# A change to a kernel

A Trainium2 kernel in Tile. Each change is traced through the code before it is run; then its result is given, and at the end why.

## The inputs

From the reference program:

~~~python
D_MODEL = 1024
BATCH = 1
SEQ = 256
DEPTH = 2
CHUNK = 64
Q_BLOCK = 128
NORM_EPS = 1e-6
MLA_HEADS = 8
MLA_Q_LORA = 512
MLA_KV_LORA = 256
MLA_NOPE = 128
MLA_ROPE = 64
MLA_V = 128
MLA_WIDTH = MLA_HEADS * MLA_V
ROPE_BASE = 10000.0
RWKV_HEAD = 64
RWKV_HEADS = D_MODEL // RWKV_HEAD
RWKV_WIDTH = RWKV_HEADS * RWKV_HEAD
RWKV_DECAY_LORA = 64
RWKV_AAA_LORA = 64
RWKV_SHIFT_COLS = 3 * RWKV_WIDTH + RWKV_DECAY_LORA + RWKV_AAA_LORA
RWKV_GN_EPS = 64e-5
GLA_HEADS = 4
GLA_KEY_WIDTH = D_MODEL // 2
GLA_WIDTH = D_MODEL
GLA_DK = GLA_KEY_WIDTH // GLA_HEADS
GLA_DV = GLA_WIDTH // GLA_HEADS
GLA_GATE_LORA = 16
GLA_GATE_NORM = 16.0
IN_SIZES = (
    MLA_Q_LORA, MLA_KV_LORA, MLA_ROPE, MLA_WIDTH,
    RWKV_SHIFT_COLS, RWKV_WIDTH,
    GLA_KEY_WIDTH, GLA_KEY_WIDTH, GLA_WIDTH, GLA_GATE_LORA, GLA_WIDTH,
    D_MODEL, D_MODEL, D_MODEL,
)
N_IN = sum(IN_SIZES)
kernel_name = "hybrid_mla_rwkv7_gla_stream_block"
_first_inputs = setup_inputs
~~~

The reference program's inputs, by name, type and shape:

~~~text
x: float32 [1, 256, 1024]
c: float32 [1, 1024]
positions: int32 [1, 256]
ada_w: float32 [2, 1024, 3072]
ada_b: float32 [2, 3072]
norm_pre: float32 [2, 1024]
norm_post: float32 [2, 1024]
w_in: float32 [2, 1024, 12240]
rwkv_mu: float32 [2, 3200]
mla_q_norm: float32 [2, 512]
mla_kv_norm: float32 [2, 256]
mla_w_uq: float32 [2, 512, 1536]
mla_w_ukv: float32 [2, 256, 2048]
mla_w_o: float32 [2, 1024, 1024]
rwkv_w0: float32 [2, 1024]
rwkv_w2: float32 [2, 64, 1024]
rwkv_a0: float32 [2, 1024]
rwkv_a2: float32 [2, 64, 1024]
rwkv_k_k: float32 [2, 1024]
rwkv_k_a: float32 [2, 1024]
rwkv_r_k: float32 [2, 16, 64]
rwkv_ln_w: float32 [2, 1024]
rwkv_ln_b: float32 [2, 1024]
rwkv_w_o: float32 [2, 1024, 1024]
gla_w2: float32 [2, 16, 512]
gla_b: float32 [2, 512]
gla_norm: float32 [2, 256]
gla_w_o: float32 [2, 1024, 1024]
w_out: float32 [2, 1024, 1024]
~~~

## The kernel

This version passes the check below. Parts that the changes do not touch are left out, as marked.

~~~python
import math
from contextlib import ExitStack
import numpy as np
import concourse.bass as bass
import concourse.tile as tile
from concourse import mybir
from concourse._compat import with_exitstack
F32 = mybir.dt.float32
BF16 = mybir.dt.bfloat16
F32R = mybir.dt.float32r
I32 = mybir.dt.int32
AF = mybir.ActivationFunctionType
ALU = mybir.AluOpType
AX = mybir.AxisListType
PSUM = bass.MemoryType.PSUM
DRAM = bass.MemoryType.DRAM
P = 128
T = 256
D = 1024
KD = 8
# ... lines 21 to 25 left out
GLA_SCALE = 128 ** -0.5
# ... lines 27 to 33 left out
S_GQ, S_GK, S_GV, S_GZ, S_GATE_C = 7, 9, 11, 15, 19
S_CQ, S_CKV, S_MZ, S_GATE_A, S_RZ, S_GATE_B = 29, 31, 32, 36, 40, 44
# ... lines 36 to 77 left out
):
    nc = tc.nc
    V, A, G, PE = nc.vector, nc.scalar, nc.gpsimd, nc.tensor
    const = ctx.enter_context(tc.tile_pool(name="const", bufs=1))
    wts = ctx.enter_context(tc.tile_pool(name="wts", bufs=2))
    lay = ctx.enter_context(tc.tile_pool(name="lay", bufs=1))
    skew = lay.tile([P, 48], F32, name="skew")
    dram = ctx.enter_context(tc.tile_pool(name="dram", bufs=2, space=DRAM))
    ps_d = ctx.enter_context(tc.tile_pool(name="ps_d", bufs=3, space=PSUM))
    ps_c = ctx.enter_context(tc.tile_pool(name="ps_c", bufs=2, space=PSUM))
    ps_m = ctx.enter_context(tc.tile_pool(name="ps_m", bufs=3, space=PSUM))
# ... lines 89 to 104 left out
    ident = cut(P)
    gmask = cut(128)
    amask = cut(P)
    halfsel = cut(2)
    sgn = cut(1)
    one_b = cut(1)
    ifreq = cut(1)
    eps6 = cut(1)
    gneps = cut(1)
# ... lines 114 to 116 left out
    def sums(ps, src, sel):
        for half in range(2):
            PE.matmul(ps[:, half], src[:, half * P:(half + 1) * P], sel, start=True, stop=True)
    def to_rows(pool, src, n, nm):
        hl = pool.tile([P, 2, 2, n], F32R, tag=f"hl{n}", name=f"hl{nm}", bufs=2)
        V.tensor_copy(hl[:, :, 0], src)
        V.tensor_sub(hl[:, :, 1], src, hl[:, :, 0].bitcast(F32))
        ps = ps_m.tile([2 * n, T], F32, tag="m", name=f"ptr{nm}")
        for half in range(2):
            PE.matmul(
                ps[:, half * P:(half + 1) * P], hl[:, half].rearrange("p a b -> p (a b)").bitcast(F32), ident,
                start=True, stop=True)
        rows = pool.tile([2 * n, T], F32R, tag=f"rows{n}", name=f"rows{nm}", bufs=2)
        A.copy(rows, ps)
        return rows
    def spread(ps, rows, j, sel):
        PE.matmul(ps, sel[:, j:j + 1].broadcast_to([sel.shape[0], P]), rows, start=True, stop=True)
    def spread2(ps, rows, j):
        PE.matmul(ps, pick8[:, j:j + 2].rearrange("p a b -> p (a b)"), rows, start=True, stop=True)
    G.memset(skew, 0.0)
    cosT = const.tile([P, T], F32, name="cosT")
    sinT = const.tile([P, T], F32, name="sinT")
    def rope_tables():
        with tc.tile_pool(name="rope", bufs=1, reuse_waits="tile") as rp:
# ... lines 141 to 181 left out
        L = Layer()
        L.par = const.tile([P, NPAR], F32, tag="par", name=f"par{l}", bufs=2)
        nc.sync.dma_start(L.par, par[l])
        L.mod = const.tile([P, 24], F32, tag="mod", name=f"mod{l}", bufs=2)
        L.der = const.tile([P, 25 + 8 + 8 + 8], F32, tag="der", name=f"der{l}", bufs=2)
        L.s1 = const.tile([P, 8], F32, tag="s1", name=f"s1_{l}", bufs=2)
        L.gcol = const.tile([P, 8], F32, tag="gcol", name=f"gcol{l}", bufs=2)
        L.p = lambda n, i=0, w=1: L.par[:, POFF[n] + i:POFF[n] + i + w]
        return L
    def derive(L):
        mu0 = POFF["mu_l"]
        G.tensor_scalar(L.der[:, 0:25], L.par[:, mu0:mu0 + 25], -1.0, 1.0, ALU.mult, ALU.add)
        G.tensor_scalar(L.der[:, 25:41], L.par[:, POFF["w0"]:POFF["w0"] + 16], 0.5, None, ALU.mult)
        G.tensor_scalar(L.der[:, 41:49], L.p("k_a", 0, 8), -1.0, 1.0, ALU.mult, ALU.add)
        L.omm = lambda n, i: L.der[:, POFF[n] - mu0 + i:POFF[n] - mu0 + i + 1]
# ... lines 197 to 202 stand in the diff
    since = [0]
    def interleave():
        since[0] += 1
        if pending and since[0] >= pending[0][0]:
            since[0] = 0
            pending.pop(0)[1]()
    def ada_part(L, l, slots, pool=None):
        for s in slots:
            for i in range(2):
                if pool is None:
# ... lines 213 to 220 left out
    def start(L, hl, firsts, order):
# ... lines 222 to 226 left out
        ss = ps_m.tile([P, 2, KD], F32, tag="m", name="ss0")
        for s in range(4):
            sq = pp.tile([P, 2, T], F32, tag="sq", name="sq0", bufs=2)
            A.activation(sq, xn[:, 2 * s:2 * s + 2], AF.Square)
            for i in range(2):
                sums(ss[:, :, 2 * s + i:2 * s + i + 1], sq[:, i], one_b)
        ri = rms_row(pp, ss, 1.0 / D, "0")
        for s in range(4):
            x2 = xn[:, 2 * s:2 * s + 2]
            V.tensor_mul(x2, x2, ri.unsqueeze(1).broadcast_to([P, 2, T]))
        slots, ks, left = [], [], {}
        def mm(w, ps, k):
            left[id(ps)] -= 1
# ... lines 240 to 246 stand in the diff
            if what == "a":
                k = len(ks)
                ada_part(L, 0, (k,), pp)
                ada_in(L, k, k + 1)
                hT = pp.tile([P, T], F32, tag="hT0", name="hT0", bufs=3)
                A.activation(hT, xn[:, k], AF.Identity, scale=L.s1[:, k:k + 1], bias=L.mod[:, k:k + 1])
                split(hhi[:, k], hlo[:, k], hT)
                ks.append(k)
                for w, ps in slots:
                    mm(w, ps, k)
            else:
                n, src, pool, tag = firsts[len(slots)]
# ... lines 259 to 269 left out
    def ada_in(L, k0=0, k1=8):
# ... lines 271 to 277 left out
    def weights(src, name, n=2048, pool=None, sub=None):
        out = []
        for c in range(0, n, CHUNK):
# ... lines 281 to 286 left out
            nc.sync.dma_start(wr, src[:, c:c + CHUNK])
            A.copy(hi, wr)
            (sub or V).tensor_sub(lo, wr, hi.bitcast(F32))
            out.append((hi, lo))
        return out
    def dense(ps, w, kt, i, act):
        ah, al = act
        at = i * kt * P
        hi, lo = w[at // CHUNK]
# ... lines 296 to 309 stand in the diff
    early, early_v = {}, {}
    def dense_pair(src, name, act, **how):
        if name in early:
            return early.pop(name)
        w = weights(src, name, **how)
        ps = ps_d.tile([P, 2, T], F32, tag="d", name=f"ps_{name}")
# ... lines 316 to 318 left out
    def split(hi, lo, src, scale=None):
        if scale is None:
            A.copy(hi, src)
# ... lines 322 to 325 left out
    def rms_row(pool, ss, inv, nm):
        r = pool.tile([P, 2, 1], F32, tag="rr", name=f"rr{nm}", bufs=2)
        V.tensor_reduce(r[:, :, 0], ss, AX.X, ALU.add)
        A.activation(r, r, AF.Sqrt, scale=inv, bias=eps6)
        V.reciprocal(r, r)
        rows = to_rows(pool, r, 1, nm)
        ps = ps_m.tile([P, T], F32, tag="m", name=f"ri{nm}")
# ... lines 333 to 352 left out
    def prenorm(L, hl, pp, xr, i):
# ... lines 354 to 357 left out
        for half in range(2):
# ... lines 359 to 362 left out
            for pr in range(2):
                for k in (2 * pr, 2 * pr + 1):
                    kk = half * 4 + k
# ... lines 366 to 369 left out
                ks = slice(half * 4 + 2 * pr, half * 4 + 2 * pr + 2)
                rows = slice(i * P, (i + 1) * P)
                split(hhi[:, ks, rows], hlo[:, ks, rows], hT[:, 2 * pr:2 * pr + 2])
    def shifted(L, dst, ps, name, i):
        A.activation(dst, ps, AF.Identity, scale=L.omm(name, i))
        V.scalar_tensor_tensor(dst[:, 1:T], ps[:, 0:T - 1], L.p(name, i), dst[:, 1:T], ALU.mult, ALU.add)
    def rw_prep(L, l, qp, h, sh):
        R = Layer()
        R.vs = rw.tile([P, 4, T], F32, tag="vs", name=f"vs{l}{qp}", bufs=2)
        R.AR = rw.tile([P, 4, 8, 2, 32], F32, tag="AR", name=f"AR{l}{qp}")
        R.BK = rw.tile([P, 4, 8, 2, 32], F32, tag="BK", name=f"BK{l}{qp}")
        R.GC = rw.tile([P, 4, 8], F32, tag="GC", name=f"GC{l}{qp}")
# ... lines 382 to 388 stand in the diff
            ks = rp.tile([P, 4, T], F32, name="ks")
            k2 = rp.tile([P, 4, T], F32, name="k2")
            rs = rp.tile([P, 4, T], F32, name="rs")
            G.memset(E1[:, :, :, 0:1], 1.0)
            for s in range(2):
                g2 = slice(2 * s, 2 * s + 2)
                pw = ps_m.tile([P, 2, T], F32, tag="m", name="pw")
                pa = ps_m.tile([P, 2, T], F32, tag="m", name="pa")
                tw = rp.tile([P, 2, T], F32, tag="t2", name="tw", bufs=3)
                ta = rp.tile([P, 2, T], F32, tag="t2", name="ta", bufs=3)
                for i in range(2):
                    c = slice((2 * s + i) * P, (2 * s + i + 1) * P)
                    PE.matmul(pw[:, i], lora[0:64, c], sh[0:64, :], start=True, stop=True)
                    PE.matmul(pa[:, i], lora[64:128, c], sh[64:128, :], start=True, stop=True)
                for i in range(2):
                    A.activation(tw[:, i], pw[:, i], AF.Tanh, scale=0.5, bias=L.hw0(qp * 4 + 2 * s + i))
                for i in range(2):
                    A.activation(ta[:, i], pa[:, i], AF.Tanh, scale=0.5, bias=L.ha0(qp * 4 + 2 * s + i))
                G.tensor_scalar(tw, tw, -0.5 * DECAY, -0.5 * DECAY, ALU.mult, ALU.add)
                cum = rp.tile([P, 2, T], F32, tag="t2", name="cum", bufs=3)
                for i in range(2):
                    V.tensor_tensor_scan(cum[:, i], m32, tw[:, i], 0.0, ALU.mult, ALU.add)
                A.activation(
                    E1[:, g2, :, 1:33].rearrange("p g c t -> p (g c) t"),
                    cum.rearrange("p g (c t) -> p (g c) t", t=32), AF.Exp)
                A.activation(E2[:, g2], cum, AF.Exp, scale=-1.0)
# ... lines 415 to 423 stand in the diff
                    g = 2 * s + i
                    j = qp * 4 + g
# ... lines 426 to 450 stand in the diff
                V.tensor_mul(k2[:, g2], k2[:, g2], bc)
                G.tensor_mul(av[:, g2], av[:, g2], k2[:, g2])
                def v3(ap):
                    return ap.rearrange("p g (c t) -> p (g c) t", t=32)
                e1 = E1[:, g2].rearrange("p g c t -> p (g c) t")
                ar = R.AR[:, g2].rearrange("p g c s t -> p (g c) s t")
                bk = R.BK[:, g2].rearrange("p g c s t -> p (g c) s t")
                V.scalar_tensor_tensor(ar[:, :, s], v3(k2[:, g2]), -1.0, e1[:, :, 0:32], ALU.mult, ALU.mult)
# ... lines 459 to 469 stand in the diff
    def rw_chain(L, l, qp, R, orw, rc):
        n = f"{l}{qp}"
        Gm = rc.tile([P, 8, 2, 2, 64], F32, name="Gm")
        for c4 in range(2):
            gr = [ps_c.tile([P, 4, 2, 64], F32, tag="c", name="gram") for _ in range(2)]
            for cc in range(4):
                ch = 4 * c4 + cc
                for gh in range(2):
                    for qi, g2 in ((0, 0), (0, 1), (1, 0), (1, 1)):
                        PE.matmul(
                            gr[qi][64 * g2:64 * g2 + 64, cc, gh],
# ... lines 481 to 490 left out
        for g2 in range(2):
# ... lines 492 to 496 left out
        Bb = rc.tile([P, 32, 32], F32, tag="s4", name="Bb", bufs=2)
# ... lines 498 to 501 left out
        Xb = rc.tile([P, 16, 32], F32, tag="s4", name="Xb", bufs=2)
# ... lines 503 to 516 left out
        Xs = rc.tile([P, 8, 2, 32], F32, name="Xs")
# ... lines 518 to 521 left out
        Y = rc.tile([P, 8, 2, 64], F32, tag="s4", name="Y", bufs=2)
        STs = [rc.tile([P, 4, 2, 64], F32, name=f"ST{i}") for i in range(2)]
        vals = [rc.tile([P, 2, 2, 2, 64], F32, name=f"vals{i}") for i in range(2)]
        for t in STs + vals:
            G.memset(t, 0.0)
        ST = None
        def rows(g2, x):
            return slice(64 * g2 + 32 * x, 64 * g2 + 32 * x + 32)
        def chan(qi):
            return slice(64 * qi, 64 * qi + 64)
        pairs = [(g2, gh) for g2 in range(2) for gh in range(2)]
        def by_token(ch):
            pt = ps_c.tile([P, 3, P], F32, tag="c", name="ptok")
            tk = None
            bks = rc.tile([P, 3 * P], F32, tag="bks", name="bks", bufs=1)
            bk, bv = bks[:, 0:2 * P], bks[:, 2 * P:3 * P]
            G.tensor_copy(bv.rearrange("p (g t) -> p g t", g=4), R.vs[:, :, 32 * ch:32 * ch + 32])
            PE.transpose(pt[:, 2], bv, ident)
            if ch < 7:
                G.tensor_mul(
                    bk.rearrange("p (g t) -> p g t", g=4), R.BK[:, :, ch].rearrange("p g s t -> p g (s t)"),
                    R.GC[:, :, ch:ch + 1].broadcast_to([P, 4, 64]))
                for gh in range(2):
                    PE.transpose(pt[:, gh], bk[:, gh * P:(gh + 1) * P], ident)
                tk = rc.tile([P, 2, P], F32, tag="tok", name="tok", bufs=2)
            for g2, gh in pairs:
                g = 2 * gh + g2
                A.copy(
                    vals[ch % 2][rows(g2, 1 - gh), :, gh, g2],
                    pt[32 * g:32 * g + 32, 2].rearrange("p (q v) -> p q v", q=2))
            if tk is not None:
# ... lines 553 to 663 stand in the diff
            else:
                V.scalar_tensor_tensor(tg, tg, 1.0, po, ALU.add, ALU.mult)
                (V if b == 2 and s == 3 else G).tensor_add(m, m, tg)
    def gla_gates(L, l, krgl, gp):
# ... lines 668 to 674 stand in the diff
            pg = ps_m.tile([P, 2, T], F32, tag="m", name="pg")
            for i in range(2):
                hd = 2 * s + i
                PE.matmul(pg[:, i], w2[64:80, hd * P:(hd + 1) * P], krgl[64:80, :], start=True, stop=True)
                A.activation(ab[:, hd], pg[:, i], AF.Abs, bias=L.p("gla_b", hd))
                V.tensor_scalar(mn[:, hd], pg[:, i], L.p("gla_b", hd), 0.0, ALU.add, ALU.min)
        A.activation(ab, ab, AF.Exp, scale=-1.0)
        A.activation(ab, ab, AF.Ln, bias=one_b)
        G.tensor_sub(mn, mn, ab)
        cum = big("cum")
        for hd in range(4):
            V.tensor_tensor_scan(cum[:, hd], m64, mn[:, hd], 0.0, ALU.mult, ALU.add)
        e1, e2, ke = big("e1"), big("e2"), big("ke")
        c4 = cum.rearrange("p h (c t) -> p (h c) t", t=64)
        A.activation(e1, cum, AF.Exp, scale=1.0 / 16)
        A.activation(e2, cum, AF.Exp, scale=-1.0 / 16)
        G.tensor_sub(
            ke.rearrange("p h (c t) -> p (h c) t", t=64),
            c4[:, :, 63:64].broadcast_to([P, 16, 64]), c4)
        A.activation(ke, ke, AF.Exp, scale=1.0 / 16)
# ... lines 695 to 701 stand in the diff
            return gp.tile([P, 2, T], F32, tag="g2", name=name, bufs=3)
        e1, e2, ke, el = gates
        qd = big("qd")
# ... lines 705 to 716 stand in the diff
        ks, qs = far[:, 0], far[:, 1]
        G.tensor_mul(ks[:, :, 0:64], kte[:, :, 0:64], el3[:, :, 1:2].broadcast_to([P, 4, 64]))
        G.tensor_copy(ks[:, :, 64:128], kte[:, :, 64:128])
        G.tensor_copy(qs[:, :, 0:64], qd[:, :, 128:192])
        G.tensor_mul(qs[:, :, 64:128], qd[:, :, 192:256], el3[:, :, 2:3].broadcast_to([P, 4, 64]))
        at = gp.tile([P, 2, 4, P], F32, tag="g4", name="at", bufs=6)
        for st in range(2):
            ts = slice(st * P, (st + 1) * P)
            pa = ps_m.tile([P, 4, P], F32, tag="m", name="pat")
            px = ps_m.tile([64, 4, 64], F32, tag="m", name="pax")
            for hd in range(4):
                PE.matmul(pa[:, hd], ki[:, hd, ts], qd[:, hd, ts], start=True, stop=True)
            for hd in range(4):
                PE.matmul(
                    px[:, hd], kte[:, hd, st * P:st * P + 64], qd[:, hd, st * P + 64:(st + 1) * P],
# ... lines 732 to 744 stand in the diff
            else:
                w = weights(win[l, S_GV + hd], f"gv{l}{hd}")
                ps = ps_d.tile([P, 2, T], F32, tag="d", name="ps_gv")
                for st in range(2):
# ... lines 749 to 754 stand in the diff
            V.tensor_copy(S, kv)
            po = ps_m.tile([P, 2, T], F32, tag="m", name="po")
            for dt in range(2):
                dc = slice(dt * P, (dt + 1) * P)
                PE.matmul(po[:, dt, 0:P], v[:, 0, dc], at[:, 0, hd], start=True, stop=True)
# ... lines 760 to 769 stand in the diff
        rn = to_rows(gp, rn, 4, f"g{l}")
        hi = [gp.tile([P, 4, T], F32R, tag="g4", name=f"ghi{i}", bufs=6) for i in range(2)]
        lo = [gp.tile([P, 4, T], F32R, tag="g4", name=f"glo{i}", bufs=6) for i in range(2)]
        for hd in range(4):
            o = og[hd // 2][:, 2 * (hd % 2):2 * (hd % 2) + 2]
            bc = ps_m.tile([P, T], F32, tag="m", name="gbc")
# ... lines 776 to 788 stand in the diff
                return mp.tile([P, 2, T], dt, tag=tag, name=name, bufs=slots[tag])
# ... lines 790 to 799 stand in the diff
            def compress(slot, npair, inv, gname, nm):
                cx, sqs = [], []
                ss = ps_m.tile([P, 2, npair], F32, tag="m", name=f"ss{nm}")
                for s in range(npair):
                    ps = dense_pair(win[l, slot + s], f"{nm}{l}{s}", h)
                    cx.append(pair("cx", "cx"))
# ... lines 806 to 812 stand in the diff
                for s in range(npair):
                    for i in range(2):
                        V.scalar_tensor_tensor(cx[s][:, i], cx[s][:, i], L.p(gname, 2 * s + i), ri, ALU.mult, ALU.mult)
                    if nm == "cq":
                        his.append(pair("cqhi", "cv", F32R))
                        los.append(pair("cqlo", "cv", F32R))
                    else:
                        parts = rw.tile([P, 2, 2, T], F32R, tag="vs", name=f"ckvp{l}", bufs=2)
                        his.append(parts[:, 0])
# ... lines 822 to 827 stand in the diff
            qn, qr, kn, vm = [], [], [], []
            for s in range(3):
                w = weights(uq[l, s], f"uq{l}{s}")
                for e in range(2):
                    ps = ps_d.tile([P, 2, T], F32, tag="d", name="ps_uq")
                    for i in range(2):
                        dense(ps[:, i], w, 4, 2 * e + i, cq)
                    if s < 2:
                        qt = pair("qn", "qk")
                        A.copy(qt, ps)
# ... lines 838 to 853 stand in the diff
                    ps = ps_d.tile([P, 2, T], F32, tag="d", name="ps_uk")
                    for i in range(2):
                        dense(ps[:, i], w, 2, 2 * e + i, ckv)
                    kn.append(pair("kn", "qk"))
                    A.copy(kn[-1], ps)
                w = weights(ukv[l, 2 * n + 1], f"uv{l}{n}", 1024)
                for st in range(2):
                    ps = ps_d.tile([P, 512], F32, tag="d", name="ps_uv")
                    dense_tok(ps, w, 2, 512, ckv, st)
                    t = pair("vm", "cv").rearrange("p a b -> p (a b)")
                    A.copy(t, ps)
                    vm.append(t)
# ... lines 866 to 871 stand in the diff
                blocks = [(scs[i][:, cols], i, slice(qt * P, (qt + 1) * P), slice(0, P * (qt + 1)))
                          for qt, cols in ((0, slice(0, P)), (1, slice(P, 384))) for i in range(2)]
                for two in (blocks[:2], blocks[2:]):
                    for o, i, qs, keys in two:
                        PE.matmul(o, qn[s][:, i, qs], kn[s][:, i, keys], start=True, stop=False)
                    for o, i, qs, keys in two:
                        g = slice(64 * i, 64 * i + 64)
                        PE.matmul(o, qr[s // 2][g, s % 2, qs], kr[g, keys], start=False, stop=True)
                for i in range(2):
                    hd = 2 * s + i
# ... lines 882 to 908 left out
                zs = zss[s]
# ... lines 910 to 914 left out
            oh = ((lambda k: his[k // 2][:, k % 2]), (lambda k: los[k // 2][:, k % 2]))
            filler(mp)
            project(mp, l, 1, S_GATE_A, h, oh, merged, "mz", 6, ahead=3)
    def rwkv_out(L, l, h, orw, pool):
        hi = rw.tile([P, KD, T], F32R, tag="AR", name=f"rhi{l}")
        lo = rw.tile([P, KD, T], F32R, tag="BK", name=f"rlo{l}")
        zss = [silu2(pool, win[l, S_RZ + s], f"rz{l}{s}", h, "mz", 6) for s in range(4)]
        for s in range(4):
            s2 = slice(2 * s, 2 * s + 2)
            zs = zss[s]
            V.tensor_mul(zs, zs, orw[:, s2])
            split(hi[:, s2], lo[:, s2], zs)
        return hi, lo
    def finish(L, Ln, l, h, merged, roh, fp):
# ... lines 929 to 953 left out
        for i in range(2):
# ... lines 955 to 963 left out
            if Ln is not None:
                nc.scalar.dma_start(xsrc[l + 1][i], xo[i])
                prenorm(Ln, hl, fp, xo[i], i)
                if i == 0:
                    early_v[l + 1] = rw.tile([P, 2, 2, T], F32, tag="vs", name=f"v{l + 1}", bufs=2)
                    evs = []
                    for hd in range(2):
                        w = weights(win[l + 1, S_GV + hd], f"gv{l + 1}{hd}")
                        evs.append((w, ps_d.tile([P, 2, T], F32, tag="d", name="ps_gv")))
# ... lines 973 to 977 left out
    L = load_params(0)
    hl = new_h(0)
    with tc.tile_pool(name="pre", bufs=1, side="right", reuse_waits="tile") as pp:
        ct = pp.tile([P, D], F32, tag="adaw", name="ct", bufs=6)
        A.activation(ct, cb, AF.Tanh, scale=0.5)
# ... lines 983 to 989 left out
    rw = ctx.enter_context(tc.tile_pool(name="rw", bufs=1))
    for l in range(DEPTH):
        h = parts_of(hl)
        derive(L)
        merged = lay.tile([P, KD, T], F32, tag="merged", name=f"merged{l}")
        sh = lay.tile([P, T], F32, tag="sh", name=f"sh{l}")
        krgl = lay.tile([P, T], F32, tag="krgl", name=f"krgl{l}")
        orw = rw.tile([P, KD, T], F32, tag="orw", name=f"orw{l}")
        ps = dense_pair(win[l, S_LORA], f"lora{l}", h)
        shifted(L, sh, ps[:, 0], "mu_l", 0)
        A.activation(sh[0:64], sh[0:64], AF.Tanh)
        A.copy(krgl[0:80], ps[0:80, 1])
        glap = ExitStack()
        gp = glap.enter_context(tc.tile_pool(name=f"gla{l}", bufs=1, side="right", reuse_waits="tile"))
        gates = gla_gates(L, l, krgl, gp)
# ... lines 1005 to 1011 stand in the diff
            if l + 1 < DEPTH:
# ... lines 1013 to 1025 stand in the diff
                interleave()
            hl = finish(L, Ln, l, h, merged, roh, fp)
        L = Ln
def _perm_r():
    idx = np.empty(1024, np.int64)
    for qp in range(2):
        for g in range(4):
            for qi in range(2):
                h = 4 * (2 * qp + qi) + g
                j = qp * 4 + g
                idx[j * 128 + 64 * qi:j * 128 + 64 * qi + 64] = h * 64 + np.arange(64)
    return idx
def _w_in_columns():
    r = _perm_r()
    nat = np.arange
    cq, ckv, kr, mz = 0, 512, 768, 832
    rr, rk, rv, wl, al, rz = 1856, 2880, 3904, 4928, 4992, 5056
    gq, gk, gv, gl, gz = 6080, 6592, 7104, 8128, 8144
# ... lines 1044 to 1063 left out
def _constants():
    p = np.arange(128)
    f = np.float32
    ident = np.eye(128, dtype=f)
# ... lines 1068 to 1080 left out
def _layout(inputs):
# ... lines 1082 to 1085 left out
    win = i["w_in"][:, :, np.maximum(cols, 0)]
# ... lines 1087 to 1091 left out
    wo = np.stack([i["gla_w_o"], i["mla_w_o"], i["rwkv_w_o"][:, r]], 1)
# ... lines 1093 to 1117 left out
def kernel(**inputs):
# ... lines 1119 to 1122 left out
    for name, a in _layout(inputs).items():
        a = np.ascontiguousarray(a)
        arrays[f"in_{name}_dram"] = a
        args.append(nc.dram_tensor(f"in_{name}_dram", a.shape, mybir.dt.from_np(a.dtype), kind="ExternalInput").ap())
    args.append(nc.dram_tensor("out_0_dram", (256, 1024), F32, kind="ExternalOutput").ap())
# ... lines 1128 to 1131 left out
~~~

## The check

Each version is built for the chip and then run in the instruction-level simulator with its race detector on. The run must end, and the outputs must be finite and agree with the reference within bounds. A version can fail by a data race, a semaphore race, a deadlock, NaN or inf, wrong values, a read of memory that it has not written, or a refusal by the build. The simulator fills memory that was never written with NaN and refuses most reads of bytes that still belong to an earlier tile. Tile gives a tile its slot at its first write; tiles of one tag take their slots in the order in which the code first writes them, while other ready work may be reordered; a deadlock over slots is found when the kernel is built. The race detector takes semaphore waits and drains, with what follows from them, as order. Queue order serves between TensorE's matmuls and transposes, except in the row-tile case below; on another engine it does not order a compute instruction's write after an earlier compute instruction's read, whatever the distance. It also counts as data races, when nothing orders them, two engines on one PSUM bank and 32-partition quadrant, reads included; two matmuls from different row tiles of one tiling mode into one bank and quadrant; and two Pool instructions in which different Q7 cores both read or both write the same 16 partitions, the cores being counted from each operand's start partition. A wait on an engine's compute instruction covers its earlier compute instructions. Most reads of SBUF or PSUM bytes last written under another tensor's name are refused, padding included.

## Change 1, to the kernel above

~~~diff
--- before.py
+++ after.py
@@ -197,6 +197,9 @@
         L.hw0 = lambda j: L.der[:, 25 + j:26 + j]
         L.ha0 = lambda j: L.der[:, 33 + j:34 + j]
         L.omka = lambda j: L.der[:, 41 + j:42 + j]
+    last = [None]
+    def behind():
+        return tc.issue_after(last[0].ins)
     pending = []
     def ada_later(every, steps):
         pending.extend((every, f) for f in steps)
@@ -240,7 +243,7 @@
             ws = slice(k * P, (k + 1) * P)
             for i, (hi, lo) in enumerate(w):
                 for j, (wt, at) in enumerate(((hi, hhi), (hi, hlo), (lo, hhi))):
-                    PE.matmul(
+                    last[0] = PE.matmul(
                         ps[:, i], wt[:, ws], at[:, k],
                         start=False, stop=i == 1 and j == 2 and left[id(ps)] == 0)
         for what in order:
@@ -296,14 +299,14 @@
         at %= CHUNK
         seq = [(w_, a_, k) for k in range(kt) for w_, a_ in ((hi, ah), (hi, al), (lo, ah))]
         for i, (wt, act, k) in enumerate(seq):
-            PE.matmul(
+            last[0] = PE.matmul(
                 ps, wt[:, at + k * P:at + (k + 1) * P], act(k), start=i == 0, stop=i == len(seq) - 1)
     def dense_tok(ps, w, kt, n, act, st):
         ah, al = act
         seq = [(j, a_, k) for k in range(kt) for j, a_ in ((0, ah), (0, al), (1, ah))]
         for i, (j, act, k) in enumerate(seq):
             wt = w[k * n // CHUNK][j]
-            PE.matmul(
+            last[0] = PE.matmul(
                 ps, act(k)[:, st * P:(st + 1) * P], wt[:, k * n % CHUNK:k * n % CHUNK + n],
                 start=i == 0, stop=i == len(seq) - 1,
             )
@@ -382,7 +385,7 @@
         n = f"{l}{qp}"
         with tc.tile_pool(name=f"rp{n}", bufs=1, side="right", reuse_waits="tile") as rp:
             lora = rp.tile([P, 512], F32, name="lora")
-            nc.sync.dma_start(lora, w2a2[l, :, qp * 512:(qp + 1) * 512])
+            nc.scalar.dma_start(lora, w2a2[l, :, qp * 512:(qp + 1) * 512])
             E1 = rp.tile([P, 4, 8, 33], F32, name="E1")
             E2 = rp.tile([P, 4, T], F32, name="E2")
             av = rp.tile([P, 4, T], F32, name="av")
@@ -415,9 +418,16 @@
                 G.tensor_scalar(av[:, g2], ta, 0.5, 0.5, ALU.mult, ALU.add)
             G.tensor_copy(R.GC, E1[:, :, :, 32])
             ssk = ps_m.tile([P, 2, 8], F32, tag="m", name="ssk")
+            def pair_sums(ps, src, s):
+                with behind():
+                    for i in range(2):
+                        g = 2 * s + i
+                        sums(ps[:, :, 2 * g:2 * g + 2], src[:, i], halfsel)
             for s in range(2):
                 g2 = slice(2 * s, 2 * s + 2)
                 ps = dense_pair(win[l, S_RK[qp] + s], f"rk{n}{s}", h)
+                if s:
+                    pair_sums(ssk, sq, 0)
                 kam = rp.tile([P, 2, T], F32, tag="t2", name="kam", bufs=3)
                 sq = rp.tile([P, 2, T], F32, tag="t2", name="sq", bufs=3)
                 for i in range(2):
@@ -426,25 +436,27 @@
                     shifted(L, ks[:, g], ps[:, i], "mu_k", j)
                     G.tensor_scalar(k2[:, g], ks[:, g], L.p("k_k", j), None, ALU.mult)
                     A.activation(sq[:, i], k2[:, g], AF.Square)
-                    sums(ssk[:, :, 2 * g:2 * g + 2], sq[:, i], halfsel)
                     G.tensor_scalar(kam[:, i], av[:, g], L.p("k_a", j), L.omka(j), ALU.mult, ALU.add)
                 V.tensor_mul(ks[:, g2], ks[:, g2], kam)
-            rn = rp.tile([P, 2, 8], F32, name="rn")
-            A.activation(rn, ssk, AF.Sqrt)
-            V.tensor_scalar_max(rn, rn, 1e-12)
-            V.reciprocal(rn, rn)
-            rn = to_rows(rp, rn, 8, f"rn{n}")
             bonp = ps_m.tile([P, 2, 8], F32, tag="m", name="bonp")
             for s in range(2):
                 g2 = slice(2 * s, 2 * s + 2)
                 ps = dense_pair(win[l, S_RR[qp] + s], f"rr{n}{s}", h)
+                if s == 0:
+                    pair_sums(ssk, sq, 1)
+                    rn = rp.tile([P, 2, 8], F32, name="rn")
+                    A.activation(rn, ssk, AF.Sqrt)
+                    V.tensor_scalar_max(rn, rn, 1e-12)
+                    V.reciprocal(rn, rn)
+                    rn = to_rows(rp, rn, 8, f"rn{n}")
+                else:
+                    pair_sums(bonp, br, 0)
                 br = rp.tile([P, 2, T], F32, tag="t2", name="br", bufs=3)
                 for i in range(2):
                     g = 2 * s + i
                     j = qp * 4 + g
                     shifted(L, rs[:, g], ps[:, i], "mu_r", j)
                     V.scalar_tensor_tensor(br[:, i], rs[:, g], L.p("r_k", j), ks[:, g], ALU.mult, ALU.mult)
-                    sums(bonp[:, :, 2 * g:2 * g + 2], br[:, i], halfsel)
                 bc = ps_m.tile([P, 2, T], F32, tag="m", name="bc")
                 for i in range(2):
                     spread2(bc[:, i], rn, 2 * (2 * s + i))
@@ -459,11 +471,13 @@
                 V.tensor_mul(ar[:, :, 1 - s], v3(rs[:, g2]), e1[:, :, 1:33])
                 G.tensor_mul(bk[:, :, s], v3(av[:, g2]), v3(E2[:, g2]))
                 G.tensor_mul(bk[:, :, 1 - s], v3(ks[:, g2]), v3(E2[:, g2]))
-            bon = rp.tile([P, 2, 8], F32, name="bon")
-            A.copy(bon, bonp)
-            R.bon = to_rows(rw, bon, 8, f"bon{n}")
             for s in range(2):
                 ps = dense_pair(win[l, S_RV[qp] + s], f"rv{n}{s}", h)
+                if s == 0:
+                    pair_sums(bonp, br, 1)
+                    bon = rp.tile([P, 2, 8], F32, name="bon")
+                    A.copy(bon, bonp)
+                    R.bon = to_rows(rw, bon, 8, f"bon{n}")
                 for i in range(2):
                     shifted(L, R.vs[:, 2 * s + i], ps[:, i], "mu_v", qp * 4 + 2 * s + i)
         return R
@@ -553,111 +567,121 @@
                 A.copy(tk, pt[:, 0:2])
             return tk
         ahead = by_token(0)
-        for ch in range(8):
-            last = ch == 7
-            tk = ahead
-            val = vals[ch % 2]
-            def of_state(ps, s):
-                if ST is not None:
+        def steps():
+            nonlocal ahead, ST
+            for ch in range(8):
+                last = ch == 7
+                tk = ahead
+                val = vals[ch % 2]
+                def of_state(ps, s):
+                    if ST is not None:
+                        for g2, gh in pairs:
+                            PE.matmul(
+                                ps[rows(g2, gh)].rearrange("p q v -> p (q v)"), R.AR[:, 2 * gh + g2, ch, s ^ gh],
+                                ST[:, 2 * gh + g2].rearrange("p q v -> p (q v)"), start=True, stop=False)
+                def of_chunk(ps, s, r, g2, gh, qi):
+                    t = 32 * (s ^ gh)
+                    PE.matmul(
+                        ps[rows(g2, gh), qi], Gm[r, ch, qi, gh, t:t + 32], val[r, qi, gh, g2],
+                        start=ST is None, stop=ST is None or qi == 1)
+                z = ps_c.tile([P, 2, 64], F32, tag="c", name="z")
+                of_state(z, 0)
+                for qi in range(2):
+                    for g2, gh in pairs:
+                        of_chunk(z, 0, rows(g2, 1 - gh), g2, gh, qi)
+                zs = rc.tile([P, 2, 64], F32, tag="zs", name="zs", bufs=2)
+                V.tensor_copy(zs, z)
+                u = ps_c.tile([P, 2, 64], F32, tag="c", name="u")
+                for qi in range(2):
                     for g2, gh in pairs:
                         PE.matmul(
-                            ps[rows(g2, gh)].rearrange("p q v -> p (q v)"), R.AR[:, 2 * gh + g2, ch, s ^ gh],
-                            ST[:, 2 * gh + g2].rearrange("p q v -> p (q v)"), start=True, stop=False)
-            def of_chunk(ps, s, r, g2, gh, qi):
-                t = 32 * (s ^ gh)
-                PE.matmul(
-                    ps[rows(g2, gh), qi], Gm[r, ch, qi, gh, t:t + 32], val[r, qi, gh, g2],
-                    start=ST is None, stop=ST is None or qi == 1)
-            z = ps_c.tile([P, 2, 64], F32, tag="c", name="z")
-            of_state(z, 0)
-            for qi in range(2):
+                            u[rows(g2, gh), qi], Xs[rows(g2, gh), ch, qi], zs[rows(g2, gh), qi],
+                            start=True, stop=True)
                 for g2, gh in pairs:
-                    of_chunk(z, 0, rows(g2, 1 - gh), g2, gh, qi)
-            zs = rc.tile([P, 2, 64], F32, tag="zs", name="zs", bufs=2)
-            V.tensor_copy(zs, z)
-            u = ps_c.tile([P, 2, 64], F32, tag="c", name="u")
-            for qi in range(2):
-                for g2, gh in pairs:
-                    PE.matmul(
-                        u[rows(g2, gh), qi], Xs[rows(g2, gh), ch, qi], zs[rows(g2, gh), qi],
-                        start=True, stop=True)
-            for g2, gh in pairs:
-                V.tensor_copy(val[rows(g2, gh), :, gh, g2], u[rows(g2, gh)])
-            if not last:
-                ahead = by_token(ch + 1)
-                sp = ps_c.tile([P, 4, 64], F32, tag="c", name="sp")
-                for gh in range(2):
-                    for qi in range(2):
-                        PE.matmul(
-                            sp[chan(qi), 2 * gh:2 * gh + 2].rearrange("p g v -> p (g v)"), tk[:, gh, chan(qi)],
-                            val[:, qi, gh].rearrange("p g v -> p (g v)"), start=True, stop=True)
-                STn = STs[ch % 2]
-                if ST is None:
-                    for qi in range(2):
-                        V.tensor_copy(STn[chan(qi), :, qi], sp[chan(qi)])
-                else:
-                    gst = rc.tile([P, 4, 64], F32, tag="gst", name="gst", bufs=1)
-                    for qi in range(2):
-                        G.tensor_mul(
-                            gst[chan(qi)], ST[chan(qi), :, qi],
-                            R.GC[chan(qi), :, ch:ch + 1].broadcast_to([64, 4, 64]))
-                    for qi in range(2):
-                        V.tensor_add(STn[chan(qi), :, qi], sp[chan(qi)], gst[chan(qi)])
-            y = ps_c.tile([P, 2, 64], F32, tag="c", name="y")
-            of_state(y, 1)
-            for qi in range(2):
-                for g2, gh in pairs:
-                    of_chunk(y, 1, chan(g2), g2, gh, qi)
-            A.copy(Y[:, ch], y)
-            if not last:
-                ST = STn
-        mean = rc.tile([P, 16], F32, name="mean")
-        var = rc.tile([P, 16], F32, name="var")
-        Yh = Y.rearrange("p c q v -> p (c q) v")
-        V.tensor_reduce(mean, Yh, AX.X, ALU.add)
-        V.tensor_scalar_mul(mean, mean, 1.0 / 64)
-        V.tensor_sub(Yh, Yh, mean.unsqueeze(2).broadcast_to([P, 16, 64]))
-        ysq = rc.tile([P, 16, 64], F32, tag="s4", name="ysq", bufs=2)
-        A.activation(ysq, Yh, AF.Square)
-        V.tensor_reduce(var, ysq, AX.X, ALU.add)
-        A.activation(var, var, AF.Sqrt, scale=1.0 / 64, bias=gneps)
-        V.reciprocal(var, var)
-        V.tensor_mul(Yh, Yh, var.unsqueeze(2).broadcast_to([P, 16, 64]))
-        for c4 in range(2):
-            ps = ps_c.tile([P, 4, P], F32, tag="c", name="yT")
-            for cc in range(4):
-                PE.transpose(ps[:, cc], Y[:, 4 * c4 + cc].rearrange("p q d -> p (q d)"), ident)
-            for g in range(4):
-                j = qp * 4 + g
-                A.activation(
-                    orw[:, j, c4 * P:(c4 + 1) * P].rearrange("p (c t) -> p c t", t=32),
-                    ps[:, :, rows(g % 2, g // 2)], AF.Identity, scale=L.p("ln_w", j), bias=L.p("ln_b", j))
-        for s in range(2):
-            bc = ps_c.tile([P, 2, T], F32, tag="c", name="bc2")
-            for i in range(2):
-                spread2(bc[:, i], R.bon, 2 * (2 * s + i))
-            bv = rc.tile([P, 2, T], F32, tag="vb", name="bv", bufs=2)
-            V.tensor_mul(bv, R.vs[:, 2 * s:2 * s + 2], bc)
-            o = orw[:, qp * 4 + 2 * s:qp * 4 + 2 * s + 2]
-            G.tensor_add(o, o, bv)
+                    V.tensor_copy(val[rows(g2, gh), :, gh, g2], u[rows(g2, gh)])
+                if not last:
+                    ahead = by_token(ch + 1)
+                    sp = ps_c.tile([P, 4, 64], F32, tag="c", name="sp")
+                    for gh in range(2):
+                        for qi in range(2):
+                            PE.matmul(
+                                sp[chan(qi), 2 * gh:2 * gh + 2].rearrange("p g v -> p (g v)"), tk[:, gh, chan(qi)],
+                                val[:, qi, gh].rearrange("p g v -> p (g v)"), start=True, stop=True)
+                    STn = STs[ch % 2]
+                    if ST is None:
+                        for qi in range(2):
+                            V.tensor_copy(STn[chan(qi), :, qi], sp[chan(qi)])
+                    else:
+                        gst = rc.tile([P, 4, 64], F32, tag="gst", name="gst", bufs=1)
+                        for qi in range(2):
+                            G.tensor_mul(
+                                gst[chan(qi)], ST[chan(qi), :, qi],
+                                R.GC[chan(qi), :, ch:ch + 1].broadcast_to([64, 4, 64]))
+                        for qi in range(2):
+                            V.tensor_add(STn[chan(qi), :, qi], sp[chan(qi)], gst[chan(qi)])
+                y = ps_c.tile([P, 2, 64], F32, tag="c", name="y")
+                of_state(y, 1)
+                for qi in range(2):
+                    for g2, gh in pairs:
+                        of_chunk(y, 1, chan(g2), g2, gh, qi)
+                A.copy(Y[:, ch], y)
+                if not last:
+                    ST = STn
+            mean = rc.tile([P, 16], F32, name="mean")
+            var = rc.tile([P, 16], F32, name="var")
+            Yh = Y.rearrange("p c q v -> p (c q) v")
+            V.tensor_reduce(mean, Yh, AX.X, ALU.add)
+            V.tensor_scalar_mul(mean, mean, 1.0 / 64)
+            V.tensor_sub(Yh, Yh, mean.unsqueeze(2).broadcast_to([P, 16, 64]))
+            ysq = rc.tile([P, 16, 64], F32, tag="s4", name="ysq", bufs=2)
+            A.activation(ysq, Yh, AF.Square)
+            V.tensor_reduce(var, ysq, AX.X, ALU.add)
+            A.activation(var, var, AF.Sqrt, scale=1.0 / 64, bias=gneps)
+            V.reciprocal(var, var)
+            V.tensor_mul(Yh, Yh, var.unsqueeze(2).broadcast_to([P, 16, 64]))
+            for c4 in range(2):
+                ps = ps_c.tile([P, 4, P], F32, tag="c", name="yT")
+                for cc in range(4):
+                    PE.transpose(ps[:, cc], Y[:, 4 * c4 + cc].rearrange("p q d -> p (q d)"), ident)
+                for g in range(4):
+                    j = qp * 4 + g
+                    A.activation(
+                        orw[:, j, c4 * P:(c4 + 1) * P].rearrange("p (c t) -> p c t", t=32),
+                        ps[:, :, rows(g % 2, g // 2)], AF.Identity, scale=L.p("ln_w", j), bias=L.p("ln_b", j))
+            for s in range(2):
+                bc = ps_c.tile([P, 2, T], F32, tag="c", name="bc2")
+                for i in range(2):
+                    spread2(bc[:, i], R.bon, 2 * (2 * s + i))
+                bv = rc.tile([P, 2, T], F32, tag="vb", name="bv", bufs=2)
+                V.tensor_mul(bv, R.vs[:, 2 * s:2 * s + 2], bc)
+                o = orw[:, qp * 4 + 2 * s:qp * 4 + 2 * s + 2]
+                G.tensor_add(o, o, bv)
+        return steps
     def silu2(pool, src, name, h, tag, bufs=2):
         ps = dense_pair(src, name, h)
         t = pool.tile([P, 2, T], F32, tag=tag, name="tz", bufs=bufs)
         A.activation(t, ps, AF.Tanh, scale=0.5)
         V.scalar_tensor_tensor(t, t, 1.0, ps, ALU.add, ALU.mult)
         return t
-    def project(pool, l, b, gate_slot, h, oh, merged, tag, bufs=2, ahead=1):
+    def project(pool, l, b, gate_slot, h, oh, merged, tag, bufs=2, ahead=1, hooks=()):
         def gate(s):
             pg = dense_pair(win[l, gate_slot + s], f"gt{l}{b}{s}", h)
             tg = pool.tile([P, 2, T], F32, tag=tag, name="tg", bufs=bufs)
             A.activation(tg, pg, AF.Tanh, scale=0.5)
             return tg
+        hooks = dict(hooks)
         tgs = [gate(s) for s in range(ahead)]
         for s in range(4):
             if s + ahead < 4:
                 tgs.append(gate(s + ahead))
             tg = tgs[s]
+            if ("gate", s) in hooks:
+                with behind():
+                    hooks["gate", s]()
             po = dense_pair(wo[l, b, s], f"wo{l}{b}{s}", oh)
+            if ("wo", s) in hooks:
+                with behind():
+                    hooks["wo", s]()
             m = merged[:, 2 * s:2 * s + 2]
             if b == 0:
                 V.scalar_tensor_tensor(m, tg, 1.0, po, ALU.add, ALU.mult)
@@ -668,7 +692,7 @@
         def big(name):
             return gp.tile([P, 4, T], F32, tag="g4", name=name, bufs=6)
         w2 = gp.tile([P, 512], F32, tag="g2", name="gw2", bufs=3)
-        nc.sync.dma_start(w2[64:80], gw2[l])
+        nc.scalar.dma_start(w2[64:80], gw2[l])
         ab = big("ab")
         mn = big("mn")
         for s in range(2):
@@ -695,7 +719,7 @@
         el = gp.tile([P, 16], F32, name="el")
         G.tensor_copy(el, e1.rearrange("p h (c t) -> p (h c) t", t=64)[:, :, 63])
         return e1, e2, ke, el
-    def gla(L, l, h, gates, merged, gp):
+    def gla(L, l, h, gates, merged, gp, steps):
         def big(name):
             return gp.tile([P, 4, T], F32, tag="g4", name=name, bufs=6)
         def small(name):
@@ -705,12 +729,15 @@
         for s in range(2):
             g2 = slice(2 * s, 2 * s + 2)
             ps = dense_pair(win[l, S_GQ + s], f"gq{l}{s}", h)
-            V.scalar_tensor_tensor(qd[:, g2], ps, GLA_SCALE, e1[:, g2], ALU.mult, ALU.mult)
+            A.activation(qd[:, g2], ps, AF.Copy, scale=GLA_SCALE)
+            V.tensor_mul(qd[:, g2], qd[:, g2], e1[:, g2])
         for s in range(2):
             g2 = slice(2 * s, 2 * s + 2)
             ps = dense_pair(win[l, S_GK + s], f"gk{l}{s}", h)
-            V.tensor_mul(e2[:, g2], e2[:, g2], ps)
-            V.tensor_mul(ke[:, g2], ke[:, g2], ps)
+            kk = small("kk")
+            A.copy(kk, ps)
+            V.tensor_mul(e2[:, g2], e2[:, g2], kk)
+            V.tensor_mul(ke[:, g2], ke[:, g2], kk)
         ki, kte = e2, ke
         el3 = el.rearrange("p (h c) -> p h c", c=4)
         far = gp.tile([P, 2, 4, P], F32, tag="g4", name="far", bufs=6)
@@ -732,13 +759,12 @@
                     start=True, stop=True)
             V.tensor_mul(at[:, st], pa, amask.unsqueeze(1).broadcast_to([P, 4, P]))
             A.copy(at[0:64, st, :, 64:128], px)
-        kt = gp.tile([P, 4, P], F32, name="kt")
-        pk = ps_m.tile([P, 4, P], F32, tag="m", name="pk")
-        for hd in range(4):
-            PE.transpose(pk[:, hd], ks[:, hd], ident)
-        A.copy(kt, pk)
         og = [big(f"og{i}") for i in range(2)]
         ss = ps_m.tile([P, 2, 4], F32, tag="m", name="gss")
+        sqs = []
+        def row_sums(hd):
+            with behind():
+                sums(ss[:, :, hd:hd + 1], sqs[hd][:, 0], one_b)
         for hd in range(4):
             if l in early_v and hd < 2:
                 v = early_v[l][:, hd]
@@ -749,6 +775,15 @@
                     dense_tok(ps[:, st], w, KD, 256, h, st)
                 v = gp.tile([P, 2, T], F32, tag="v", name="v", bufs=2)
                 A.copy(v, ps)
+            if hd == 0:
+                with behind():
+                    kt = gp.tile([P, 4, P], F32, name="kt")
+                    pk = ps_m.tile([P, 4, P], F32, tag="m", name="pk")
+                    for i in range(4):
+                        PE.transpose(pk[:, i], ks[:, i], ident)
+                    A.copy(kt, pk)
+            else:
+                row_sums(hd - 1)
             kv = ps_m.tile([P, T], F32, tag="m", name="kv")
             PE.matmul(kv, kt[:, hd], v[:, 0], start=True, stop=True)
             S = gp.tile([P, T], F32, tag="S", name="S", bufs=2)
@@ -760,10 +795,12 @@
                 PE.matmul(po[:, dt, P:T], v[:, 1, dc], at[:, 1, hd], start=True, stop=False)
                 PE.matmul(po[:, dt, P:T], S[:, dc], qs[:, hd], start=False, stop=True)
             sq = small("gsq")
+            sqs.append(sq)
             A.activation(sq, po, AF.Square)
             V.tensor_copy(og[hd // 2][:, 2 * (hd % 2):2 * (hd % 2) + 2], po)
-            G.tensor_add(sq[:, 0], sq[:, 0], sq[:, 1])
-            sums(ss[:, :, hd:hd + 1], sq[:, 0], one_b)
+            V.tensor_add(sq[:, 0], sq[:, 0], sq[:, 1])
+        zss = [silu2(gp, win[l, S_GZ], f"gz{l}0", h, "g2", 3)]
+        row_sums(3)
         rn = gp.tile([P, 2, 4], F32, name="grn")
         A.activation(rn, ss, AF.Sqrt, scale=1.0 / 256, bias=eps6)
         V.reciprocal(rn, rn)
@@ -776,13 +813,14 @@
             spread(bc, rn, hd, pick4)
             for dt in range(2):
                 V.scalar_tensor_tensor(o[:, dt], o[:, dt], L.p("gla_norm", dt), bc, ALU.mult, ALU.mult)
-            zs = silu2(gp, win[l, S_GZ + hd], f"gz{l}{hd}", h, "g2", 3)
-            G.tensor_mul(o, o, zs)
+            if hd:
+                zss.append(silu2(gp, win[l, S_GZ + hd], f"gz{l}{hd}", h, "g2", 3))
+            G.tensor_mul(o, o, zss[hd])
             s2 = slice(2 * (hd % 2), 2 * (hd % 2) + 2)
             split(hi[hd // 2][:, s2], lo[hd // 2][:, s2], o)
         oh = ((lambda k: hi[k // 4][:, k % 4]), (lambda k: lo[k // 4][:, k % 4]))
-        project(gp, l, 0, S_GATE_C, h, oh, merged, "g2", 3)
-    def mla(L, l, h, krgl, merged, filler):
+        project(gp, l, 0, S_GATE_C, h, oh, merged, "g2", 3, hooks={("wo" if l == 0 else "gate", 0): steps})
+    def mla(L, l, h, krgl, merged, filler, steps):
         with tc.tile_pool(name=f"mla{l}", bufs=1, side="right", reuse_waits="tile") as mp:
             slots = {"cx": 3, "rot": 2, "cv": 4, "qk": 6}
             def pair(name, tag, dt=F32):
@@ -790,10 +828,11 @@
             def rotate(ps, name):
                 a = pair("rota", "rot")
                 b = pair("rotb", "rot")
-                V.tensor_mul(a, ps, cosT.unsqueeze(1).broadcast_to([P, 2, T]))
+                A.copy(a, ps)
                 for q in range(4):
                     src, dst = slice(32 * (q ^ 1), 32 * (q ^ 1) + 32), slice(32 * q, 32 * q + 32)
-                    V.tensor_mul(b[dst], ps[src], sinT[src].unsqueeze(1).broadcast_to([32, 2, T]))
+                    V.tensor_mul(b[dst], a[src], sinT[src].unsqueeze(1).broadcast_to([32, 2, T]))
+                V.tensor_mul(a, a, cosT.unsqueeze(1).broadcast_to([P, 2, T]))
                 r = pair(name, "cx")
                 G.tensor_add(r, a, b)
                 return r
@@ -806,7 +845,7 @@
                     A.copy(cx[s], ps)
                     sq = pair("csq", "rot")
                     A.activation(sq, ps, AF.Square)
-                    G.tensor_add(sq[:, 0], sq[:, 0], sq[:, 1])
+                    V.tensor_add(sq[:, 0], sq[:, 0], sq[:, 1])
                     sums(ss[:, :, s:s + 1], sq[:, 0], one_b)
                 ri = rms_row(mp, ss, inv, nm)
                 his, los = [], []
@@ -822,6 +861,16 @@
                         los.append(parts[:, 1])
                     split(his[s], los[s], cx[s])
                 return (lambda k: his[k // 2][:, k % 2]), (lambda k: los[k // 2][:, k % 2])
+            pk = ps_m.tile([P, T], F32, tag="m", name="pkr")
+            for q in range(2):
+                PE.matmul(pk[64 * q:64 * q + 64], ident[0:64, 0:64], krgl[0:64, :], start=True, stop=True)
+            kr = mp.tile([P, T], F32, tag="kr", name="kr", bufs=1)
+            krb = pair("krb", "rot")[:, 0]
+            V.tensor_mul(kr, pk, cosT)
+            for q in range(4):
+                src, dst = slice(32 * (q ^ 1), 32 * (q ^ 1) + 32), slice(32 * q, 32 * q + 32)
+                V.tensor_mul(krb[dst], pk[src], sinT[src])
+            G.tensor_add(kr, kr, krb)
             cq = compress(S_CQ, 2, 1.0 / 512, "q_norm", "cq")
             ckv = compress(S_CKV, 1, 1.0 / 256, "kv_norm", "ckv")
             zss = [silu2(mp, win[l, S_MZ + s], f"mz{l}{s}", h, "mz", 6) for s in range(2)]
@@ -838,16 +887,6 @@
                         qn.append(qt)
                     else:
                         qr.append(rotate(ps, "qr"))
-            pk = ps_m.tile([P, T], F32, tag="m", name="pkr")
-            for q in range(2):
-                PE.matmul(pk[64 * q:64 * q + 64], ident[0:64, 0:64], krgl[0:64, :], start=True, stop=True)
-            kr = mp.tile([P, T], F32, tag="kr", name="kr", bufs=1)
-            krb = pair("krb", "rot")[:, 0]
-            V.tensor_mul(kr, pk, cosT)
-            for q in range(4):
-                src, dst = slice(32 * (q ^ 1), 32 * (q ^ 1) + 32), slice(32 * q, 32 * q + 32)
-                V.tensor_mul(krb[dst], pk[src], sinT[src])
-            G.tensor_add(kr, kr, krb)
             def keys_values(n):
                 w = weights(ukv[l, 2 * n], f"uk{l}{n}", 1024)
                 for e in range(2):
@@ -866,6 +905,8 @@
             his, los = [], []
             for n in range(2):
                 keys_values(n)
+            with behind():
+                steps()
             for s in range(4):
                 po = None
                 scs = [ps_m.tile([P, 384], F32, tag="m", name="sc") for _ in range(2)]
@@ -1005,7 +1046,7 @@
         R = rw_prep(L, l, 0, h, sh)
         Ln = None
         with tc.tile_pool(name=f"rc{l}0", bufs=1, reuse_waits="tile") as rc:
-            rw_chain(L, l, 0, R, orw, rc)
+            steps = rw_chain(L, l, 0, R, orw, rc)
             if l == 0:
                 ada_later(4, [lambda s=s, L=L: ada_part(L, 0, (s,)) for s in range(8, 12)])
                 ada_later(1, [lambda L=L: ada_gate(L)])
@@ -1013,13 +1054,13 @@
                 Ln = load_params(l + 1)
                 ada_later(6, [lambda s=s, L=Ln, l=l: ada_part(L, l + 1, (s,)) for s in range(12)])
                 ada_later(1, [lambda L=Ln: ada_in(L), lambda L=Ln: ada_gate(L)])
-            gla(L, l, h, gates, merged, gp)
+            gla(L, l, h, gates, merged, gp, steps)
             glap.close()
             R = rw_prep(L, l, 1, h, sh)
         with tc.tile_pool(name=f"rc{l}1", bufs=1, reuse_waits="tile") as rc:
-            rw_chain(L, l, 1, R, orw, rc)
+            steps = rw_chain(L, l, 1, R, orw, rc)
             roh = []
-            mla(L, l, h, krgl, merged, lambda pool: roh.extend(rwkv_out(L, l, h, orw, pool)))
+            mla(L, l, h, krgl, merged, lambda pool: roh.extend(rwkv_out(L, l, h, orw, pool)), steps)
         with tc.tile_pool(name=f"fin{l}", bufs=1, side="right", reuse_waits="tile") as fp:
             while pending:
                 since[0] = 99
~~~

### Trace

1. The hunks, in order.
- `last`, `behind()`: a host-side record of the latest dense matmul, and `tc.issue_after` on it.
- `mm`, `dense`, `dense_tok` record into `last[0]`.
- `rw_prep`: the `lora` DMA moves to the scalar queue. `pair_sums` delays the sums into `ssk` and `bonp` (tag "m") past the next dense pair; `rn` and `bon` move along. Tag "t2" (3 slots) holds `sq`, `br`.
- `rw_chain`: the chunk loop and tail become a closure `steps`.
- `project` gains `hooks`.
- `gla_gates`: the `gw2` DMA moves to the scalar queue.
- `gla`: `qd` goes through ScalarE, new `kk` (tag "g2", 3 slots), `kt`/`pk` move into hd 0, row sums are delayed, `gz0` comes early, one add moves to VectorE.
- `mla`: `rotate` reads a copy; a `csq` add moves to VectorE; the `kr` block moves ahead of `compress`; `steps()` runs after `keys_values`.
- Callers pass `steps`.

2. Does the local `last = ch == 7` break `behind()`? It is assigned inside `steps`, so it is local there. `behind` is defined beside the list and reads the outer cell. `nonlocal ahead, ST` finds both bound in `rw_chain` (`ST = None`, `ahead = by_token(0)`). `of_state` and `of_chunk` read the same `ST` cell. At ch=0 it is None; at ch=1 it is `STs[0]`; at ch=7 it is `STs[6 % 2]`=`STs[0]`, set at the end of ch=6. Names close.

3. Can the added edges form a cycle? Each points from a TensorE instruction traced in the block to a dense matmul traced earlier, since `last[0]` is read when the block is entered. No dense call stands inside `steps`, `row_sums` or `pair_sums`. All edges point backward in the trace. First uses come after `start` or the lora dense pair, so `last[0]` is not None. For l=1, hd=0, `early_v` skips the weights and the edge goes to an older matmul, harmlessly.

4. `sq` and `br` in `rw_prep`, which iteration's tile? At s=1 `pair_sums(ssk, sq, 0)` precedes the new `sq = rp.tile`, so it reads s=0's tile into columns 0:4 (g=0,1). After the `rr` pair at s=0, `pair_sums(ssk, sq, 1)` reads the second tile into columns 4:8. `rn` follows, with all 8 columns of both halves written. `bonp`: `br` of s=0 at s=1, `br` of s=1 at the first `rv`. Columns are complete before `A.copy(bon, bonp)`.

5. "t2" slots: after tw, ta and cum, the order of first writes is sq0/kam0, sq1/kam1, br0, br1. While sq0 awaits its sums, kam0 is freed by `V.tensor_mul(ks...)`. sq0's sums are traced before kam1/sq1 and need neither. The same holds for sq1 before br0 and br0 before br1. No tile waits on a later one of its tag.

6. "m" slots (3 banks) in `rw_prep`: ssk; then the `to_rows` bank, up to the copy; `bc`; then `bonp`, whose first write is now at s=1 of the `rr` loop; `bc` again; later the `bonp` release and the `bon` bank. ssk is read by `A.activation(rn, ssk...)` before the `to_rows` write. At most two of these are live at a time, and in the first `rw_prep` the early `rv000`, also of tag "m", holds a third until the `rv` loop; ssk was already open across a dense pair in the old order. Each sum is one `start=True, stop=True` matmul, so clearing bits in the bank loses nothing: by the Trainium skill's PSUM page `first_mm` clears bits, not data.

7. `steps` delayed: do its inputs survive? Chain 0 reads `R.AR`, `R.BK`, `R.GC`, `R.vs`, `R.bon`. The next writers of AR, BK, GC come from `rw_prep(L, l, 1...)`, traced after `gla` and so after `steps`. Pool `rc` stays open around both `gla` and `mla`, as the `with` blocks show. Chain 1: `rhi` and `rlo` (tags AR, BK) come through `filler`, after `steps`.

8. Tag "vs", 2 slots: R(0), R(1), `ckvp`, then `early_v`, R'(0), R'(1), `ckvp'`. `ckvp` is now written before chain 1's `steps` reads R(1). It needs one free slot: R(0), last read in `steps` inside `gla`, gives it. `early_v` is first written in `finish`, after the `ckv` matmuls and `steps` in `mla`, so both slots are free for it. In layer 1, R'(0) takes the slot that `early_v` left free, R'(1) takes `early_v`'s after hd 1, and `ckvp'` takes R'(0)'s. No tile waits on a later one.

9. `orw` is written in `steps` and read in `rwkv_out`, called by `filler` later. The halves j=0..3 and 4..7 come from the two chains. Closed by trace order.

10. "c" banks: `by_token(0)` fills `pt`, freed by ScalarE copies; `tok` has 2 slots and tk(0) stays live until `sp`. In `steps` the order z, u, pt, sp, y with 2 banks is unchanged. Row tiles: in z, quadrant 2·g2+gh takes `of_chunk` from row tile 2·g2+1−gh only, after a full-height `of_state`. A reused bank waits for its reader, which waited for the matmuls. The hooks change neighbours, not these writes.

11. `gla`, "g2": kk (a full [P,2,T] written by `A.copy`), then gsq tiles, tz, tg. `row_sums(hd-1)` precedes the write of the next `sq`; `zss[0]` coexists with sqs[3], two of three. `if hd:` appends three more, so `zss[hd]` matches. `qd` is scale·ps, then times e1: the same product. The Copy activation reads fp32 PSUM, which ScalarE may do.

12. "g4": `far` is now read by the `kt` transposes inside hd 0. og0 is first written there; e1 is free after `qd`, since `el` was copied earlier. og1 at hd 2 finds e2, ke or qd released. The four ghi/glo tiles need `far` and `at`, finished with hd 3. "m": pk, kv, po, gss; gss is first written at hd 1, then kv and po make three live. pk is freed by `A.copy(kt, pk)`, which needs nothing later.

13. `rotate`: `a` is written by ScalarE, read in 32-partition pieces with `sinT[src]`, then overwritten by `V.tensor_mul(a, a, cosT...)`. Is that overwrite ordered after VectorE's own reads? Queue order would not serve, but both are tile accesses and Tile tracks WAR and places the wait. Both SBUF inputs start in quadrant `src`, so the VectorE page's hang condition for differing quadrants is not met. Sign and source are unchanged.

14. `kr` block: `krgl[0:64]` was written before `gla_gates`; both 64-row halves of pk are written from row tile 0 before the reads. krb takes a "rot" slot released by `G.tensor_add(kr, kr, krb)` before the second csq or later needs it. kr has its own tag and lives until the scores.

15. DMAs on the scalar queue write whole `lora` and `w2[64:80]`, the rows read. The DMA page allows a plain copy from ACT. The adds moved to VectorE have legal SBUF operands. Pool instructions in `steps` are as before: `gst` at partitions 64–127 is followed by VectorE readers before its one slot is rewritten.

16. Left out are the attention lines and `ada_part`; nothing printed depends on a new order there. The riskiest new access is `ckvp` written while R(1).vs waits for the delayed `steps`, closed by R(0)'s reads ending in `gla`. The forecast is a pass.

Verdict before the run: it passes the check (chance of passing: 86 in 100).

### Result

The version passed the check. It also gave the right result on a Trainium2 chip.

## Why change 1 passed

A near version read memory that it had not written, or went out of bounds:

~~~text
RuntimeError: Attempt to read data for sbuf tensor og0_1480 (id: 238) accessed memory that's potentially conflicting with
  - e2_736 (line 693, id: 120)
~~~

From that version to this one:

~~~diff
--- before.py
+++ after.py
@@ -780,6 +780,6 @@
                     kt = gp.tile([P, 4, P], F32, name="kt")
                     pk = ps_m.tile([P, 4, P], F32, tag="m", name="pk")
-                    for hd in range(4):
-                        PE.transpose(pk[:, hd], ks[:, hd], ident)
+                    for i in range(4):
+                        PE.transpose(pk[:, i], ks[:, i], ident)
                     A.copy(kt, pk)
             else:
~~~

The easiest place to break was the `kt`/`pk` block moved inside `for hd in range(4)` under `if hd == 0:`. Python rebinds a loop name without a new scope, so the inner loop's name decides which head the rest of the outer body handles. With `for i in range(4):`, `hd` stays 0. The body then reads `kt[:, 0]` and `at[:, 0, 0]` and writes `og[0][:, 0:2]`.

The near version's inner `for hd in range(4):` left `hd` at 3. Its first trip paired v of head 0 with head 3's operands and wrote `og[1][:, 2:4]`. The later trips wrote `og[0][:, 2:4]`, `og[1][:, 0:2]` and `og[1][:, 2:4]`, so nothing wrote `og[0][:, 0:2]`. The normalising loop then read those bytes as `o` for head 0. The message fits: the read of `og0_1480` met bytes still belonging to `e2_736`, an earlier tile of tag "g4". The message names the two tiles, not the reading instruction; the `scalar_tensor_tensor` on `o` is the likely one.

The rule comes from Python's scoping in the code and from the message. In the passing version the four trips cover both halves of both `og` tiles before any read, and the chip run also gave the right result.

The trace in hindsight. The forecast was right. Step 12 came closest: it followed `og0`, `og1`, `pk` and `gss` through their slots, but took for granted that trip 0 writes `og0`. It never asked whether the moved inner loop leaves `hd` alone, which is what the near version got wrong. Step 11 followed `zss[hd]` and `sqs[3]` without that question too. The result settles for this version the slot and bank orders of steps 5, 6, 8 and 12, since the build found no deadlock, and the retimed `steps` of steps 7 and 10. Step 16 leaves the attention lines and `ada_part` aside as not printed. Its riskiest access, `ckvp` on tag "vs", was not the place where the near version broke.

To carry over. When a block holding its own loop is moved into the body of another Python loop, check that its loop name differs from every outer name used after it. Then list which slices of each tile the outer trips write before the first read.
